# A change to a kernel

A Trainium2 kernel in raw Bass. Each change is traced through the code before it is run; then its result is given, and at the end why.

## The inputs

From the reference program:

~~~python
D_MODEL = 1024
BATCH = 1
SEQ = 512
DEPTH = 1
N_META = 16
BLOCK = 128
LEAD = BLOCK
FOX_HD = 64
FOX_HEADS = D_MODEL // FOX_HD
FOX_W = FOX_HEADS * FOX_HD
RET_HEADS = 4
RET_DK = D_MODEL // (2 * RET_HEADS)
RET_DV = 2 * RET_DK
RET_QK = RET_HEADS * RET_DK
RET_V = RET_HEADS * RET_DV
D_FF = ((8 * D_MODEL // 3 + 127) // 128) * 128
IN_SIZES = (FOX_W, FOX_W, FOX_W, FOX_HEADS, RET_QK, RET_QK, RET_V, RET_V, D_MODEL, D_MODEL)
N_IN = sum(IN_SIZES)
IN_SPLITS = [int(s) for s in np.cumsum(IN_SIZES)[:-1]]
EPS = 1e-6
GN_EPS = 1e-5
ROPE_BASE = 10000.0
FORGET_BIAS_INIT = 3.0
NEG = -1e30
_first_inputs = first_inputs
_narrow_inputs = first_inputs
DEPTH_2 = 2
GRID_W = 64
CTX_LEN = 256
HEAD_DIM = 64
NA_HEADS = 6
NA_WIN_R = 8
NA_WIN_C = 16
SG_GROUPS = 4
SG_CHUNK = 128
GQA_Q_HEADS = 6
GQA_KV_HEADS = 2
Q_BLOCK = 128
ROPE_THETA = 10000.0
D_A = NA_HEADS * HEAD_DIM
D_B = SG_GROUPS * HEAD_DIM
D_C = GQA_Q_HEADS * HEAD_DIM
D_MIX = D_A + D_B + D_C
N_MOD = 6
def setup_inputs(seed=0):
    out = dict(first_inputs(seed))
    for name, value in second_inputs(seed + 1).items():
        if name != "x":
            out[name + "_2"] = value
    return out
def setup_inputs(seed=0):
    import zlib
    import numpy as np
    out = dict(_drawn_inputs(seed))
    spreads = {}
    factors = {'b_mod_2': 4.01,
     'rpb_2': 34.637,
     'b_s_2': 35.327,
     'g_sgu_2': 39.426,
     'g_q_2': 8.0,
     'g_k_2': 8.0,
     'g_out_2': 8.0}
    for name, (base, spread) in spreads.items():
        noise = np.random.default_rng([zlib.crc32(name.encode()), seed]).standard_normal(out[name].shape)
        drawn = base * np.exp(spread * noise) if base else spread * noise
        out[name] = jnp.asarray(drawn.astype(out[name].dtype))
    for name, factor in factors.items():
        out[name] = (out[name] * factor).astype(out[name].dtype)
    return out
~~~

## The kernel

This version passes the check below. Parts that the changes do not touch are left out, as marked.

~~~python
import concourse.bass as bass
from concourse import mybir
import numpy as np
F32 = mybir.dt.float32
F32R = mybir.dt.float32r
BF16 = mybir.dt.bfloat16
U16 = mybir.dt.uint16
ACT = mybir.ActivationFunctionType
ALU = mybir.AluOpType
AX = mybir.AxisListType.X
D = 1024
KT = 8
# ... lines 13 to 15 left out
T1 = NMETA + TX
# ... lines 17 to 22 stand in the diff
VEC = {}
_n = 0
# ... lines 25 to 31 stand in the diff
MODS = [(l, m) for l in range(2) for m in range(24)]
# ... lines 33 to 37 left out
    def did(self, *keys):
        self.n += self.step
        for k in keys:
            self.at[k] = self.n
        return self.sem, self.step
    def here(self, key):
        self.at[key] = self.n
    def of(self, key):
        return self.sem, self.at[key] if self.known else 0
# ... lines 47 to 49 left out
    def then_inc(self, sem, step):
        return self
class Count:
# ... lines 53 to 56 left out
    def activation(self, *a, **k):
        return Counted()
# ... lines 59 to 70 left out
    def reciprocal(self, *a, **k):
        return Counted()
# ... lines 73 to 77 left out
        return Counted()
# ... lines 79 to 84 stand in the diff
        self.nc, self.A, self.out = nc, A, out
        self.order, self.bank_of, self.slot, self.before, self.opened = [], {}, {}, {}, {}
        self.mm = Signal(nc.alloc_semaphore("matmuls"))
# ... lines 88 to 90 left out
        self.dve = Signal(nc.alloc_semaphore("vector_results"))
# ... lines 92 to 98 left out
        self.PS = nc.alloc_psum_tensor("PS", [128, 8, 512], F32)
# ... lines 100 to 105 left out
        if key not in self.loads:
# ... lines 107 to 127 left out
        self.RS, p = at("RS", [128, 3, 528], F32, p)
        self.SM, p = at("SM", [128, 112], F32, p)
# ... lines 130 to 155 left out
        self.AG, p = at("AG", [128, 4, 4, 2], F32, p)
        self.AY, p = at("AY", [128, 2, 4, 4], F32, p)
# ... lines 158 to 231 left out
    def vec(self, name, k=0):
        a = VEC[name][0] + k
        return self.V[:, a:a + 1]
# ... lines 235 to 241 left out
    def psb(self, b, n=512, p=128):
        return self.PS[0:p, b, 0:n]
    def psb2(self, b, a, z, p=128):
        return self.PS[:, :, :].rearrange("p b n -> p (b n)")[0:p, b * 512 + a:b * 512 + z]
    def bank(self, key):
        return self.bank_of[key]
    def fence(self, name):
        return [(s, ("bar", name)) for s in (self.mm, self.act, self.dve, self.pool)]
    def plans(self):
        vec, mod = self.vec, self.mod
# ... lines 252 to 297 left out
    def fox_rs(self, which, m, i):
        n = FOX_CH[which][i][1]
        t = (self.RS, self.RS2)[fox_slot(which, m, i)]
        return t[:, 0, 0:n], t[:, 1, 0:n], self.RS[:, 2, 0:n]
    def qk_out(self, l, s, c):
        dst, nm, m, chs, g, mul = qk_item(l, s)
# ... lines 304 to 306 left out
    def qk_third(self, l, s, c):
        c0, n = self.norms[f"a{l}"].chunks[c]
        dst, nm, m, chs, g, mul = qk_item(l, s)
        t = {"QA": self.QA, "KA": self.KA, "QC": self.QC, "KC": self.KC}[dst]
        return t[:, m, c0 - 16:c0 - 16 + n]
    def zvar(self, l):
        return self.SM[:, 48:60].rearrange("p (i c) -> p i c", c=2)[:, 0:6 - 2 * l, 1]
# ... lines 314 to 316 left out
class Norm:
    def __init__(self, p, id, chunks, scale, bias, dst, off, XC, SQ, PA, ready, needs):
        self.id, self.chunks, self.scale, self.bias, self.dst, self.off = id, chunks, scale, bias, dst, off
        self.XC, self.SQ, self.PA, self.ready, self.needs, self.p = XC, SQ, PA, ready, needs, p
        self.rms = bias is None
        self.eps = 1e-6 / ALPHA ** 2 if id[0] in "bd" else 1e-6
    def n(self, i):
        return self.chunks[i][1]
# ... lines 325 to 342 left out
    def rs(self, i, j):
        a = 264 * (i % 2)
        return self.p.RS[:, j, a:a + self.n(i)]
# ... lines 346 to 365 left out
TWO = [(0, 264), (264, 264)]
LAT = [(16, 512)]
# ... lines 368 to 370 left out
FOX_CH = {"q": LAT, "k": TWO}
# ... lines 372 to 378 left out
QK_ITEMS = [("QC", "qc", 0, "gq", 0.125), ("QA", "qa", 0, None, 0.125), ("KC", "kc", 0, "gk", 1.0),
# ... lines 380 to 398 left out
def fox_before(which, m, i):
    n = FOX_ORDER.index((which, m, i)) - 2
    return FOX_ORDER[n] if n >= 0 else None
def stacked_fox(p, h):
    return [(p.act, ("sk_twice", h)), (p.pool, ("sq_low", h)), (p.pool, ("sk_low", h)), (p.dve, ("sk_low", h))]
def qk_item(l, s):
    dst, nm, m, g, mul = QK_ITEMS[s]
# ... lines 406 to 420 left out
def qk_means(l):
    return [(t, c) for s in range(14) for t, f, c in qk_steps(l, s) if f == "mean"]
# ... lines 423 to 447 left out
    for N in norms:
# ... lines 449 to 561 left out
    def __init__(self, n, h, i, half, blocks, ready, out, add=(), bias=None):
        self.n, self.h, self.i, self.half, self.blocks, self.ready = n, h, i, half, blocks, ready
        self.out, self.add, self.bias, self.hooks = out, add, bias, []
class FoxUnits:
    def __init__(self, p):
        self.p, self.id, self.l, self.Pb, self.PT, self.units = p, "fox", None, p.Pb, p.PT, []
# ... lines 568 to 588 left out
class LatentUnits:
    def __init__(self, p, l):
        self.p, self.id, self.l, self.Pb, self.PT, self.units = p, f"l{l}", l, p.PbA, p.PTA, []
        self.last, self.out_by = {}, {}
        nz = 6 - 2 * l
# ... lines 594 to 639 left out
class Engine:
# ... lines 641 to 655 left out
    def ahead(self):
        order, before = self.p.order, self.p.before
# ... lines 658 to 681 left out
class TensorE(Engine):
    def begin(self, e):
        super().begin(e)
        self.mark, self.bank, self.free, self.divided = self.p.mm, 0, [[] for _ in range(8)], False
        self.empty, self.held, self.closed, self.events = self.p.slot_numbers("base"), {}, set(), {}
        self.parts, self.turn = {}, {}
    def take(self, key, *freed, n=1, part=None):
        if self.divided:
            of = self.parts[part]
            b = of[self.turn[part] % len(of)]
            self.turn[part] += 1
        else:
            if n == 2 and self.bank % 2:
                self.bank += 1
            b = self.bank % 8
            self.bank = (b + n) % 8
        for i in range(b, b + n):
            for s, k in self.free[i]:
                self.e.wait_ge(*s.of(k))
            self.free[i] = []
        self.free[b] = list(freed)
        if n == 2:
            self.free[b + 1] = list(freed)
        self.p.bank_of[key] = b
        return b
# ... lines 707 to 711 left out
        self.divided, self.bank = False, 0
# ... lines 713 to 739 left out
    def lin(self, name, idx, kt, X, off, chunks, key, freed, ready=None, first=0):
# ... lines 741 to 755 left out
    def lin_tok(self, name, g, X, tiles, key, freed, ready=None):
# ... lines 757 to 775 left out
    def tile_item(self, name, idx, kt, X, off, at, key, freed, first, last, ready=None, start=0):
# ... lines 777 to 796 left out
    def step(self, what, *a):
# ... lines 798 to 846 left out
        elif what == "qk":
            l, s, first, last, c = a
            N = p.norms[f"a{l}"]
            dst, nm, m, chs, g, mul = qk_item(l, s)
# ... lines 851 to 884 left out
    def mean(self, N, i):
        p, e = self.p, self.e
        b = self.take(("mean", N.id, i), (p.act, ("mean", N.id, i)))
        for g in (0, 1):
            for k in range(4 * g, 4 * g + 4):
                for s, x in N.ready(i, k):
# ... lines 891 to 900 stand in the diff
    def centre(self, N, i):
        self.total(N, "mu", i, (self.p.dve, ("xs", N.id, i, 1)))
    def square(self, N, i):
# ... lines 904 to 906 left out
        b = self.take(("square", N.id, i), (p.act, ("square", N.id, i)))
        for g in (0, 1):
            e.wait_ge(*p.act.of(("sq", N.id, i, g)))
# ... lines 910 to 916 stand in the diff
        for c, (c0, n) in enumerate(chs):
            self.rope(p.PRM, p.rot(s, c), n, ("r", s, c), [(p.act, ("rot", s, c))])
    def rope(self, perm, src, n, key, ready):
        p, e = self.p, self.e
        b = self.take(("rope", *key), (p.dve, ("sin", *key)))
        for s, x in ready:
            e.wait_ge(*s.of(x))
        e.matmul(p.psb(b, n), perm, src, start=True, stop=True).then_inc(*p.mm.did(("rope", *key)))
    def features(self, src, tiles, cols, key, freed, ready=None):
# ... lines 926 to 968 left out
    def ret_out(self, u):
# ... lines 970 to 972 left out
        e.wait_ge(*p.dve.of(("rs", u)))
# ... lines 974 to 1008 left out
    def project(self, which, m, i, k0, k1):
# ... lines 1010 to 1017 left out
        if k0 == 0:
            self.half_bank = self.take(("pr", which, m, i), (p.act, ("pr", which, m, i)))
        for k in range(k0, k1):
            t = self.mm3(p.psb(self.half_bank, n), wh[:, k * 128:k * 128 + 128], wl[:, k * 128:k * 128 + 128],
# ... lines 1022 to 1025 left out
                self.finished(u)
# ... lines 1027 to 1033 stand in the diff
    def attention(self, A):
# ... lines 1035 to 1104 left out
    def head_mean(self, l, s, c):
# ... lines 1106 to 1112 stand in the diff
    def projections(self, l):
        p, e = self.p, self.e
        for s in range(3, 14):
            if s < 10:
                dst, nm, m, chs, g, mul = qk_item(l, s)
# ... lines 1118 to 1146 left out
            self.features(p.OT, tiles, (3, 4, 5, 6, 7, 0, 1, 2), ("of", l, ci), lambda f: (p.dve, ("of", l, ci, f)),
                          lambda f: [(p.scaled_by(f)[0], ("scaled", l, tiles[-1], p.scaled_by(f)[1]))])
# ... lines 1149 to 1160 left out
        self.run(p.sequences[3])
# ... lines 1162 to 1168 stand in the diff
        e.wait_ge(*p.w_arrived(i))
        if p.before[i] is not None:
            e.wait_ge(*p.mm.of(("w", p.before[i])))
# ... lines 1172 to 1189 left out
    def step(self, what, *a):
# ... lines 1191 to 1237 left out
        elif what == "qk":
            l, s, first, last, c = a
            dst, nm, m, chs, g, mul = qk_item(l, s)
            self.begin_tile(f"w2_{nm}", (l, m), 1024, first)
            e.wait_ge(*p.mm.of(("qk3", l, s, c)))
            e.activation(p.qk_third(l, s, c), p.psb(p.bank(("qk3", l, s, c)), 256), ACT.Copy,
                         scale=mul if g is None else 1.0).then_inc(
# ... lines 1245 to 1248 left out
    def mod_copy(self, n):
# ... lines 1250 to 1254 left out
        e.activation(p.MT[:, n % 2, :], p.psb(p.bank(("msum", n))), ACT.Copy).then_inc(
            *p.act.did(("msum", n)))
    def evacuate(self, N, kind, key, i):
        p, e = self.p, self.e
        x, before = self.partial_sum(N, kind, i)
        e.wait_ge(*p.mm.of((key, N.id, i)))
        if before:
            e.wait_ge(*p.mm.of(before))
        e.activation(N.PA[:, x, 0:N.n(i)], p.psb(p.bank((key, N.id, i)), N.n(i)), ACT.Copy, scale=32.0).then_inc(
            *p.act.did((key, N.id, i)))
    def squares(self, N, i):
        p, e = self.p, self.e
        for g in (0, 1):
            if N.rms:
# ... lines 1269 to 1271 left out
            else:
# ... lines 1273 to 1282 stand in the diff
        for s, x in N.needs:
            e.wait_ge(*s.of(x))
        for g in (0, 1):
            if N.rms:
                e.wait_ge(*p.dve.of(("xn", N.id, i, 4 * g + 3)))
            else:
                e.wait_ge(*p.dve.of(("xn", N.id, i, g)))
                for k in range(4 * g, 4 * g + 4):
                    e.activation(N.xc(i, k), N.xc(i, k), ACT.Identity, bias=N.bias(k, c),
                                 scale=N.scale(k, c)).then_inc(*p.act.did(("end", N.id, i, k)))
# ... lines 1293 to 1296 left out
    def silu(self, f, j, c):
        p, e = self.p, self.e
# ... lines 1299 to 1304 stand in the diff
        p, e = self.p, self.e
        ci = sum(1 for j0, nj in CH if j0 <= j) - 1
# ... lines 1307 to 1311 left out
    def rotated(self, s, c):
# ... lines 1313 to 1315 left out
        e.activation(p.rot(s, c), p.psb(p.bank(("rot", s, c)), n), ACT.Copy).then_inc(*p.act.did(("rot", s, c)))
    def retention(self):
# ... lines 1318 to 1328 left out
        for u in range(17):
            if u < 16 and u % 2 == 0:
                m = u // 2
                self.lin("w_rg", (m,))
# ... lines 1333 to 1338 stand in the diff
                h, i = divmod(u - 1, 4)
                e.wait_ge(*p.mm.of(("ro", u - 1)))
                e.wait_ge(*p.dve.of(("gstat", h, i)))
# ... lines 1342 to 1349 stand in the diff
        for i in range(1, n, 2):
            e.wait_ge(*p.mm.of((*key, i)))
            e.activation(dst[:, i, base:base + 256], p.psb(p.bank((*key, i)), 256), ACT.Copy).then_inc(
                *p.act.did((*key, i)))
    def fox(self):
# ... lines 1355 to 1358 left out
        for c, (c0, n) in enumerate(TWO):
            e.wait_ge(*p.mm.of(("ff", c)))
            e.activation(z[:, c0:c0 + n], p.psb(p.bank(("ff", c)), n, 16), ACT.Identity,
                         bias=p.vec("bf")[0:16]).then_inc(*p.act.did(("ff", c)))
# ... lines 1363 to 1368 stand in the diff
        self.project("q", 0, 0, 0, 8)
# ... lines 1370 to 1386 left out
        for f in range(8):
            e.wait_ge(*p.mm.of(("ya", f)))
            e.activation(p.YA[:, f, :], p.psb(p.bank(("ya", f))), ACT.Copy).then_inc(*p.act.did(("ya", f)))
# ... lines 1390 to 1397 left out
    def project(self, which, m, i, k0, k1):
# ... lines 1399 to 1410 left out
        e.activation(o, p.psb(p.bank(("pr", which, m, i)), n), ACT.Copy).then_inc(*p.act.did(("pr", which, m, i)))
        e.wait_ge(*p.act.of(("pr", which, m, i)))
        before = fox_before(which, m, i)
        if before:
            e.wait_ge(*p.mm.of(("ms", *before)))
        e.activation(p.SQT[:, fox_slot(which, m, i), 0:n], o, ACT.Square).then_inc(*p.act.did(("psq", which, m, i)))
        if i == len(chs) - 1:
            self.finished(self.half)
# ... lines 1419 to 1426 stand in the diff
        q, k = p.Q[r0:r0 + 64, m % 2, :], p.K[r0:r0 + 64, m % 2, :]
        o = 64 - r0
        e.wait_ge(*p.dve.of(("scale", "q", m, 0)))
        e.wait_ge(*p.dve.of(("scale", "k", m, 1)))
        if h >= 2:
            e.wait_ge(*p.mm.of(("a", "fox", 4 * h - 5)))
        e.activation(p.QS[r0:r0 + 64, s, :], q, ACT.Copy).then_inc(*p.act.did(("sq_high", h)))
# ... lines 1434 to 1439 stand in the diff
# ... lines 1440 to 1444 left out
    def exp(self, A, u):
# ... lines 1446 to 1452 left out
        e.activation(A.Pb[:, u % 3, 0:n], p.psb2(p.bank(("a", A.id, u)), 0, n), ACT.Exp,
                     bias=p.SM[:, u % 4:u % 4 + 1], accum_out=p.SM[:, 4 + u % 4:5 + u % 4]).then_inc(
# ... lines 1455 to 1487 left out
    def mix(self):
        p, e = self.p, self.e
        for br, (wg, wo, Y, S, G) in enumerate((("w_ga", "w_of", p.YAs, p.YA, p.GT),
# ... lines 1491 to 1493 left out
            for m in range(8):
                self.lin(wg, (m,))
                self.lin(wo, (m,))
# ... lines 1497 to 1502 stand in the diff
# ... lines 1503 to 1508 left out
    def projections(self, l):
        p, e = self.p, self.e
        for s in range(3, 14):
            if s < 10:
                dst, nm, m, chs, g, mul = qk_item(l, s)
# ... lines 1514 to 1519 left out
            if s < 10:
                for c, (c0, n) in enumerate(chs):
                    e.wait_ge(*p.mm.of(("qk", l, s, c)))
                    e.activation(p.qk_out(l, s, c), p.psb(p.bank(("qk", l, s, c)), n), ACT.Copy,
                                 scale=mul if g is None else 1.0).then_inc(*p.act.did(("qk", l, s, c)))
            elif s < 12:
                self.values_out(p.VA, ("va", l, s - 10), 6, (s - 10) * 256)
            else:
# ... lines 1528 to 1533 stand in the diff
# ... lines 1534 to 1537 left out
    def head_square(self, l, s, c):
# ... lines 1539 to 1541 left out
        before = qk_before(l, s, c)
        if before:
# ... lines 1544 to 1552 stand in the diff
        nq = 768 - 256 * l
        n = HEADS.index(h)
# ... lines 1555 to 1568 left out
        e.activation(p.KSA[o:o + 64, s, :], k, ACT.Copy).then_inc(*p.act.did(("sk_twice", l, h)))
# ... lines 1570 to 1577 stand in the diff
        A = p.latent_units[l]
# ... lines 1579 to 1582 left out
        e.activation(p.SQ3[:, 0:z - a], p.OT[:, i, a:z], ACT.Square,
                     accum_out=p.SM[:, 32 + 6 * g + i:33 + 6 * g + i]).then_inc(*p.act.did(("gsq", l, i, g)))
# ... lines 1585 to 1591 stand in the diff
        e.wait_ge(*p.dve.of(("grecip", l, 6)))
        e.activation(o, o, ACT.Copy, scale=p.SM[:, 72 + 6 * g + i:73 + 6 * g + i]).then_inc(
# ... lines 1594 to 1601 left out
    def output(self, l):
        p, e = self.p, self.e
        nz = 6 - 2 * l
# ... lines 1605 to 1608 left out
        for ci in (1, 0) if l == 0 else (0,):
            c0, n = QS[l][ci]
            for f in (3, 4, 5, 6, 7, 0, 1, 2):
                e.wait_ge(*p.mm.of(("of", l, ci, f)))
                e.activation(p.O[0][:, f, c0 - 16:c0 - 16 + n], p.psb(p.bank(("of", l, ci, f)), n), ACT.Copy,
                             scale=p.vec(f"gout{l}", f)).then_inc(*p.act.did(("of_high", l, ci, f)))
    def program(self, e):
        self.begin(e)
        p = self.p
        e.dma_start(p.V[:, :], p.A["vec"]).then_inc(*p.const_in.did())
        e.dma_start(p.CF[:, :, :], p.A["cf"]).then_inc(*p.const_in.did())
# ... lines 1620 to 1625 stand in the diff
        self.fox()
# ... lines 1627 to 1633 left out
class VectorE(Engine):
    def begin(self, e):
        super().begin(e)
        self.mark = self.p.dve
# ... lines 1638 to 1711 left out
    def mod_turn(self, n):
# ... lines 1713 to 1715 left out
        for j, (l, m) in enumerate(self.mod_tiles(n)):
            other, x = (ALU.mult, 1.0 / ALPHA) if m // 8 in (2, 5) else (ALU.add, 1.0 if m // 8 in (1, 4) else 0.0)
            e.tensor_scalar(p.MOD[:, l, m, :], p.psb2(b, 2 * j, 2 * j + 2), p.vec(f"bmod{l}", m), x, ALU.add,
                            other).then_inc(*p.dve.did(("mod", l, m)))
# ... lines 1720 to 1727 stand in the diff
        e.wait_ge(*dve.of((*key, 2)))
        e.scalar_tensor_tensor(y, t, 1.5 * mul, y, ALU.add, ALU.mult).then_inc(*dve.did((*key, 3)))
        e.wait_ge(*dve.of((*key, 3)))
    def centre(self, N, i):
# ... lines 1732 to 1734 left out
        for g in (0, 1):
            e.tensor_tensor(N.xc4(i, g), N.h4(i, g), N.wide(p.psb(b, N.n(i)), i), ALU.subtract).then_inc(
                *p.dve.did(("xs", N.id, i, g)))
    def root_norm(self, N, i):
        p, e = self.p, self.e
        x, y, t = (N.rs(i, j) for j in range(3))
# ... lines 1741 to 1747 stand in the diff
        if N.rms:
            for k in range(8):
                e.scalar_tensor_tensor(N.xc(i, k), N.h(i, k), N.scale(k, 0), y, ALU.mult, ALU.mult).then_inc(
                    *p.dve.did(("xn", N.id, i, k)))
        else:
            for g in (0, 1):
                e.tensor_tensor(N.xc4(i, g), N.xc4(i, g), N.wide(y, i), ALU.mult).then_inc(
                    *p.dve.did(("xn", N.id, i, g)))
# ... lines 1756 to 1759 left out
    def gated(self, f, j, c):
# ... lines 1761 to 1764 left out
        e.tensor_tensor(x, x, p.psb(p.bank(("fb", f.tag, j, c)), f.chunks[c][1]), ALU.mult).then_inc(
# ... lines 1766 to 1799 left out
    def rope(self, n, col, sin, rt, key, ready):
# ... lines 1801 to 1804 left out
        e.tensor_tensor(rt, p.psb(p.bank(("rope", *key)), n), sin[:, 1, col:col + n], ALU.mult).then_inc(
# ... lines 1806 to 1811 left out
    def values_out(self, dst, key, n, base, meta=False):
        p, e = self.p, self.e
        for i in range(0, n, 2):
            rows = NMETA if meta and i == 0 else 128
            e.wait_ge(*p.mm.of((*key, i)))
            e.tensor_copy(dst[0:rows, i, base:base + 256], p.psb(p.bank((*key, i)), 256, rows)).then_inc(
# ... lines 1818 to 1846 left out
    def ret_scores(self, u):
# ... lines 1848 to 1850 left out
        e.wait_ge(*p.mm.of(("rs", u)))
# ... lines 1852 to 1858 left out
        e.tensor_tensor(p.SS[0:NMETA, u % 2, 4, :], p.psb2(b, 512, 640, NMETA), p.DT[0:NMETA, h, a:a + 128],
                        ALU.mult).then_inc(*p.dve.did(("rs", u)))
    def ret_norm(self, u):
# ... lines 1862 to 1864 left out
        e.bn_stats(p.ST[:, u % 4, 0:6], p.psb(p.bank(("ro", u)), 256)).then_inc(*p.dve.did(("gstat", h, i)))
        e.wait_ge(*p.dve.of(("gstat", h, i)))
        e.bn_aggr(p.AG[:, h, i, :], p.ST[:, u % 4, 0:6]).then_inc(*p.dve.did(("gaggr", h, i)))
        if i < 3:
# ... lines 1869 to 1876 stand in the diff
            e.tensor_scalar(yt, yt, p.AG[:, h, j, 0:1], y[:, j:j + 1], ALU.subtract, ALU.mult).then_inc(
                *p.dve.did(("gn", h, j)))
    def fox(self):
# ... lines 1880 to 1887 left out
        e.wait_ge(*p.act.of("ln"))
        e.wait_ge(*dve.of("f2"))
        e.reciprocal(u_, u_).then_inc(*dve.did("f3"))
# ... lines 1891 to 1931 left out
    def fox_step(self, m, f, *a):
        if f == "project":
# ... lines 1934 to 1941 stand in the diff
            self.stack(2 * m + a[0])
# ... lines 1943 to 1949 left out
    def project(self, which, m, i, k0, k1):
        if i == 0 and k0 == 0:
            self.half = self.get("w_f" + which, (m,), 1024)
        if k1 == 8 and i == len(FOX_CH[which]) - 1:
            self.finished(self.half)
    def root(self, which, m, i):
        p, e = self.p, self.e
        x, r, y = p.fox_rs(which, m, i)
        e.wait_ge(*p.mm.of(("ms", which, m, i)))
        before = fox_before(which, m, i)
        if before:
# ... lines 1961 to 1971 stand in the diff
        o = p.fox_raw(which, m, i)
        e.wait_ge(*p.pool.of(("refined", which, m, i)))
        e.scalar_tensor_tensor(o, o, p.vec("f" + which), r, ALU.mult, ALU.mult).then_inc(
            *p.dve.did(("scale", which, m, i)))
# ... lines 1976 to 1983 left out
    def maximum(self, A, u):
# ... lines 1985 to 1990 left out
        if d.bias is not None:
            e.wait_ge(*p.pool.of(("bias", A.id, d.h)))
            e.tensor_tensor(p.psb2(b, 0, 512), p.psb2(b, 0, 512), d.bias, ALU.add).then_inc(
# ... lines 1994 to 1997 left out
        e.tensor_reduce(p.SM[:, u % 4:u % 4 + 1], p.psb2(b, 0, d.n), AX, ALU.max, negate=True).then_inc(
            *p.dve.did(("max", A.id, u)))
    def sums(self, A, u):
# ... lines 2001 to 2004 left out
        e.reciprocal(p.SM[:, 8 + 2 * (u % 4):9 + 2 * (u % 4)], p.SM[:, 4 + u % 4:5 + u % 4]).then_inc(
            *p.dve.did(("rc", A.id, u)))
    def outputs(self, A, u):
# ... lines 2008 to 2011 left out
        e.tensor_scalar(d.out, p.psb2(p.bank(("c", A.id, u)), 64 * d.half, 64 * d.half + 64),
                        p.SM[:, 8 + 2 * (u % 4):9 + 2 * (u % 4)], None, ALU.mult).then_inc(*p.dve.did(("o", A.id, u)))
# ... lines 2014 to 2034 left out
        for br, (wg, wo, Y, S, G) in enumerate((("w_ga", "w_of", p.YAs, p.YA, p.GT),
                                                ("w_gb", "w_or", p.YBs, p.YB, p.GT2))):
# ... lines 2037 to 2050 left out
                e.tensor_tensor(p.M1[:, m, :], p.M1[:, m, :], g, ALU.add).then_inc(*p.dve.did(("both", br, m)))
# ... lines 2052 to 2056 left out
    def projections(self, l):
        p, e = self.p, self.e
        for s in range(3, 14):
            if s < 10:
                dst, nm, m, chs, g, mul = qk_item(l, s)
# ... lines 2062 to 2070 left out
    def tick(self, l, s):
        p = self.p
        for t, f, c in qk_steps(l, s):
            if f == "mean":
                self.head_mean(l, t, c)
            elif f == "scale":
# ... lines 2077 to 2082 left out
                self.rope_add(p.qk_out(l, t, c), p.RTA[:, 0, 0:512], ("x", l, t))
    def head_mean(self, l, s, c):
        p, e = self.p, self.e
        n = qk_item(l, s)[3][c][1]
        e.wait_ge(*p.mm.of(("hm", l, s, c)))
        e.tensor_scalar(p.RS[:, 0, 0:n], p.psb(p.bank(("hm", l, s, c)), n), 1e-6, None, ALU.add).then_inc(
            *p.dve.did(("hm", l, s, c)))
    def head_rms(self, l, s, c):
        p, e = self.p, self.e
# ... lines 2092 to 2098 stand in the diff
        p, e = self.p, self.e
# ... lines 2100 to 2117 left out
    def gate_norm(self, l):
        p, e = self.p, self.e
        nz = 6 - 2 * l
        for i in range(nz):
            st = p.SM[:, 32 + 6 * (i % 2):38 + 6 * (i % 2)]
            e.bn_stats(st, p.ZV[:, i, :]).then_inc(*p.dve.did(("zst", l, i)))
            e.wait_ge(*p.dve.of(("zst", l, i)))
# ... lines 2125 to 2132 stand in the diff
        e.tensor_scalar(zv, zv, p.SM[:, 48 + 2 * i:49 + 2 * i], p.SM[:, 60 + i:61 + i], ALU.subtract,
                        ALU.mult).then_inc(*p.dve.did(("zs", l, i)))
    def gating(self, l, i):
# ... lines 2136 to 2138 left out
        for g in range(4):
            e.scalar_tensor_tensor(p.OT[:, i, 384 + g * 64:448 + g * 64], p.psb2(b, g * 64, g * 64 + 64),
                                   p.vec(f"bs{l}", g), p.ZU[:, i, g * 64:g * 64 + 64], ALU.add,
                                   ALU.mult).then_inc(*p.dve.did(("zg", l, i, g)))
    def group_root(self, l, a, z):
        p, e = self.p, self.e
        nz = 6 - 2 * l
        for g in range(a // 6, z // 6):
            x = p.SM[:, 32 + 6 * g:32 + 6 * g + nz]
            e.wait_ge(*p.act.of(("gsq", l, nz - 1, g)))
# ... lines 2149 to 2155 stand in the diff
        self.fence(f"qkv{l}")
# ... lines 2157 to 2159 left out
    def output(self, l):
        p, e = self.p, self.e
        nz = 6 - 2 * l
        self.group_root(l, 0, 6)
        for i in range(nz):
            o = p.OT[:, i, 0:384]
            e.tensor_scalar(o, o, p.SM[:, 72 + i:73 + i], None, ALU.mult).then_inc(*p.dve.did(("scaled", l, i, 0)))
# ... lines 2167 to 2170 left out
                e.scalar_tensor_tensor(p.O[1][:, f, c0 - 16:c0 - 16 + n], p.psb(p.bank(("of", l, ci, f)), n),
                                       p.vec(f"gout{l}", f), p.O[0][:, f, c0 - 16:c0 - 16 + n].bitcast(F32),
                                       ALU.mult, ALU.subtract).then_inc(*p.dve.did(("of", l, ci, f)))
    def program(self, e):
# ... lines 2175 to 2179 left out
        e.tensor_copy(p.SC[:, :, 0:2], p.SM[:, 80:96].rearrange("p (k c) -> p k c", c=2)).then_inc(*p.dve.did("c"))
# ... lines 2181 to 2190 left out
class PoolE(Engine):
    def begin(self, e):
        super().begin(e)
        self.mark = self.p.pool
# ... lines 2195 to 2258 left out
    def fox_step(self, m, f, *a):
        if f == "refine":
            self.refine(a[0], m, a[1])
        elif f == "stack":
            self.stack(2 * m + a[0])
    def refine(self, which, m, i):
        p, e = self.p, self.e
# ... lines 2266 to 2272 stand in the diff
        e.tensor_tensor(y, y, x, ALU.mult).then_inc(*p.pool.did((*k, 1)))
        e.wait_ge(*p.pool.of((*k, 1)))
        e.tensor_scalar(y, y, -0.5 * mul, 1.5 * mul, ALU.mult, ALU.add).then_inc(*p.pool.did((*k, 2)))
        e.wait_ge(*p.pool.of((*k, 2)))
        e.tensor_tensor(r, r, y, ALU.mult).then_inc(*p.pool.did(("refined", which, m, i)))
# ... lines 2278 to 2350 left out
    def bias_add(self, A, h):
# ... lines 2352 to 2356 left out
        e.tensor_tensor(b, b, p.BM[:, :], ALU.add).then_inc(*p.pool.did(("bias", A.id, h)))
# ... lines 2358 to 2363 left out
    def group_scale(self, l, i):
# ... lines 2365 to 2368 left out
        e.tensor_scalar(o, o, p.SM[:, 78 + i:79 + i], None, ALU.mult).then_inc(*p.pool.did(("scaled", l, i, 1)))
# ... lines 2370 to 2473 left out
def _layout(i):
# ... lines 2475 to 2526 left out
    v = np.zeros((128, NVEC), np.float32)
    def put(name, arr):
        s, n = VEC[name]
        v[:, s:s + n] = arr
    pick = np.zeros((128, 2), np.float32)
# ... lines 2532 to 2537 stand in the diff
    put("bgate", cols(i["b_gate"][0]))
    put("retgn", cols(i["ret_gn"][0]))
    put("fq", np.tile(i["fox_q_norm"][0], 2)[:, None])
    put("fk", np.tile(i["fox_k_norm"][0], 2)[:, None])
    put("bf", np.pad(i["b_forget"][0], (0, 112))[:, None])
    put("c", np.stack([cols(i["c_2"][0]), cols(i["c_ctx_2"])], 2).reshape(128, 16))
    for l in range(2):
        put(f"bmod{l}", cols(i["b_mod_2"][l]))
        put(f"gq{l}", np.tile(i["g_q_2"][l], 2)[:, None])
        put(f"gk{l}", np.tile(i["g_k_2"][l], 2)[:, None])
# ... lines 2548 to 2566 left out
~~~

## The check

Each version is built for the chip and then run in the instruction-level simulator with its race detector on. The run must end, and the outputs must be finite and agree with the reference within bounds. A version can fail by a data race, a semaphore race, a deadlock, NaN or inf, wrong values, a read of memory that it has not written, or a refusal by the build. The simulator fills memory that was never written with NaN and refuses most reads of bytes that still belong to an earlier tile. The race detector takes semaphore waits and drains, with what follows from them, as order. Queue order serves between TensorE's matmuls and transposes, except in the row-tile case below; on another engine it does not order a compute instruction's write after an earlier compute instruction's read, whatever the distance. It also counts as data races, when nothing orders them, two engines on one PSUM bank and 32-partition quadrant, reads included; two matmuls from different row tiles of one tiling mode into one bank and quadrant; and two Pool instructions in which different Q7 cores both read or both write the same 16 partitions, the cores being counted from each operand's start partition. A wait on an engine's compute instruction covers its earlier compute instructions. Most reads of SBUF or PSUM bytes last written under another tensor's name are refused, padding included.

## Change 1, to the kernel above

~~~diff
--- before.py
+++ after.py
@@ -17,6 +17,7 @@
 NFF = 22
 CH = [(0, 8), (8, 7), (15, 7)]
 ALPHA = (2 * 2) ** 0.25
+EPS = [1e-6, 1e-6 / ALPHA ** 2, 1e-5, 0.0]
 BASE = 16512
 TOP = 188256
 NW, AHEAD = 4, 1
@@ -25,7 +26,8 @@
 for _name, _w in [("ffn1", 8), ("mix", 8), ("ffn2", 8), ("bgate", 16), ("retgn", 8), ("fq", 1), ("fk", 1),
                   ("bf", 1), ("c", 16), ("bmod0", 48), ("bmod1", 48), ("gq0", 1), ("gk0", 1), ("gq1", 1),
                   ("gk1", 1), ("gout0", 8), ("gout1", 8), ("ln1g0", 8), ("ln1g1", 8), ("ln1b0", 8),
-                  ("ln1b1", 8), ("ln2g0", 8), ("ln2g1", 8), ("ln2b0", 8), ("ln2b1", 8), ("bs0", 4), ("bs1", 4), ("sum", 2)]:
+                  ("ln1b1", 8), ("ln2g0", 8), ("ln2g1", 8), ("ln2b0", 8), ("ln2b1", 8), ("bs0", 4), ("bs1", 4), ("sum", 2),
+                  ("eps", 4)]:
     VEC[_name] = (_n, _w)
     _n += _w
 NVEC = _n
@@ -79,6 +81,8 @@
     def dma_start(self, *a, **k):
         return Counted()
     def wait_ge(self, *a, **k):
+        return None
+    def preload_act_table_set(self, *a):
         return None
 class Shared:
     def __init__(self, nc, A, out):
@@ -891,10 +895,10 @@
                     e.wait_ge(*s.of(x))
             x = self.quarter_sums(b, lambda k: N.h(i, 4 * g + k), g, N.n(i))
         x.then_inc(*p.mm.did(("mean", N.id, i)))
-    def total(self, N, kind, i, freed):
+    def total(self, N, kind, i, *freed):
         p, e = self.p, self.e
         x, before = self.partial_sum(N, kind, i)
-        b = self.take((kind, N.id, i), freed)
+        b = self.take((kind, N.id, i), *freed)
         e.wait_ge(*p.act.of(("mean" if kind == "mu" else "square", N.id, i)))
         e.matmul(p.psb(b, N.n(i)), p.ONES, N.PA[:, x, 0:N.n(i)], start=True, stop=True).then_inc(
             *p.mm.did((kind, N.id, i)))
@@ -910,7 +914,7 @@
             x = self.quarter_sums(b, lambda k: N.sq4(i, g)[:, k, :], g, N.n(i))
         x.then_inc(*p.mm.did(("square", N.id, i)))
     def root_sum(self, N, i):
-        self.total(N, "var", i, (self.p.dve, ("eps", N.id, i)))
+        self.total(N, "var", i, (self.p.dve, ("eps", N.id, i)), (self.p.act, ("guess", N.id, i, "ln")))
     def ret_turn(self, s):
         p = self.p
         nm, m, chs = ret_item(s)
@@ -1027,7 +1031,7 @@
     def root(self, which, m, i):
         p, e = self.p, self.e
         n = FOX_CH[which][i][1]
-        b = self.take(("ms", which, m, i), (p.dve, ("ms", which, m, i)))
+        b = self.take(("ms", which, m, i), (p.dve, ("ms", which, m, i)), (p.act, ("mguess", which, m, i, "ln")))
         e.wait_ge(*p.act.of(("psq", which, m, i)))
         e.matmul(p.psb(b, n), p.BLK, p.SQT[:, fox_slot(which, m, i), 0:n], start=True, stop=True).then_inc(
             *p.mm.did(("ms", which, m, i)))
@@ -1106,7 +1110,7 @@
         p, e = self.p, self.e
         o = qk_item(l, s)
         c0, n = o[3][c]
-        b = self.take(("hm", l, s, c), (p.dve, ("hm", l, s, c)))
+        b = self.take(("hm", l, s, c), (p.dve, ("hm", l, s, c)), (p.act, ("hguess", l, s, c, "ln")))
         e.wait_ge(*p.act.of(("hsq", l, s, c)))
         e.matmul(p.psb(b, n), p.BLK, p.SQA[:, qk_slot(l, s, c), 0:n], start=True, stop=True).then_inc(
             *p.mm.did(("hm", l, s, c)))
@@ -1162,7 +1166,7 @@
 class ScalarE(Engine):
     def begin(self, e):
         super().begin(e)
-        self.mark = self.p.act
+        self.mark, self.logs, self.row = self.p.act, False, {}
     def split(self, i):
         p, e = self.p, self.e
         cols = p.order[i][2]
@@ -1273,10 +1277,23 @@
                 e.wait_ge(*p.dve.of(("xs", N.id, i, g)))
             e.activation(N.sq4(i, g), N.h4(i, g) if N.rms else N.xc4(i, g), ACT.Square).then_inc(
                 *p.act.did(("sq", N.id, i, g)))
+    def log_tables(self):
+        if not self.logs:
+            self.e.preload_act_table_set("natural_log_exp_and_others")
+            self.logs = True
+    def guess(self, y, x, eps, key):
+        e, act = self.e, self.p.act
+        self.log_tables()
+        e.activation(y, x, ACT.Ln, bias=self.p.vec("eps", EPS.index(eps))).then_inc(*act.did((*key, "ln")))
+        e.wait_ge(*act.of((*key, "ln")))
+        e.activation(y, y, ACT.Exp, scale=-0.5).then_inc(*act.did(key))
     def root_norm(self, N, i):
         p, e = self.p, self.e
-        e.wait_ge(*p.dve.of(("eps", N.id, i)))
-        e.activation(N.rs(i, 1), N.rs(i, 0), ACT.Sqrt).then_inc(*p.act.did(("sqrt", N.id, i)))
+        e.wait_ge(*p.mm.of(("var", N.id, i)))
+        if i % 2 in self.row:
+            e.wait_ge(*p.dve.of(self.row[i % 2]))
+        self.row[i % 2] = ("xn", N.id, i, 7 if N.rms else 1)
+        self.guess(N.rs(i, 1), p.psb(p.bank(("var", N.id, i)), N.n(i)), N.eps, ("guess", N.id, i))
     def apply(self, N, i):
         p, e = self.p, self.e
         c = N.cond(i)
@@ -1299,6 +1316,7 @@
         e.wait_ge(*p.mm.of(("fa", f.tag, j, c)))
         if j:
             e.wait_ge(*p.pool.of(("hid", f.tag, j - 1, c)))
+        self.logs = False
         e.activation(f.tm(c), p.psb(p.bank(("fa", f.tag, j, c)), f.chunks[c][1]), ACT.Silu).then_inc(
             *p.act.did(("silu", f.tag, j, c)))
     def hidden_high(self, f, j, c):
@@ -1333,6 +1351,7 @@
                 if u == 0:
                     self.fence("rot")
                 e.wait_ge(*p.mm.of(("rg", m, 0)))
+                self.logs = False
                 e.activation(p.SG[:, m, :], p.psb(p.bank(("rg", m, 0))), ACT.Silu).then_inc(
                     *p.act.did(("rg", m)))
             if u >= 1:
@@ -1342,8 +1361,8 @@
                 e.activation(p.YT[:, i, h * 256:h * 256 + 256], p.psb(p.bank(("ro", u - 1)), 256), ACT.Copy).then_inc(
                     *p.act.did(("ro", u - 1)))
                 if i == 3:
-                    e.wait_ge(*p.dve.of(("geps", h)))
-                    e.activation(p.AY[:, 0, h, :], p.AG[:, h, :, 1], ACT.Sqrt).then_inc(*p.act.did(("gsqrt", h)))
+                    e.wait_ge(*p.dve.of(("gaggr", h, i)))
+                    self.guess(p.AY[:, 0, h, :], p.AG[:, h, :, 1], 1e-5, ("gguess", h))
         self.bar("yb")
     def values_out(self, dst, key, n, base, meta=False):
         p, e = self.p, self.e
@@ -1363,6 +1382,7 @@
         e.wait_ge(*p.act.of(("ff", 1)))
         e.activation(az, z, ACT.Abs).then_inc(*p.act.did("abs"))
         e.wait_ge(*p.act.of("abs"))
+        self.log_tables()
         e.activation(az, az, ACT.Exp, scale=-1.0).then_inc(*p.act.did("eabs"))
         e.wait_ge(*p.dve.of("f1"))
         e.activation(r_, u_, ACT.Ln).then_inc(*p.act.did("ln"))
@@ -1419,8 +1439,11 @@
     def root(self, which, m, i):
         p, e = self.p, self.e
         x, r, y = p.fox_rs(which, m, i)
-        e.wait_ge(*p.dve.of(("ms", which, m, i)))
-        e.activation(r, x, ACT.Sqrt).then_inc(*p.act.did(("msqrt", which, m, i)))
+        e.wait_ge(*p.mm.of(("ms", which, m, i)))
+        before = fox_before(which, m, i)
+        if before:
+            e.wait_ge(*p.dve.of(("scale", *before)))
+        self.guess(r, p.psb(p.bank(("ms", which, m, i)), FOX_CH[which][i][1]), 1e-6, ("mguess", which, m, i))
     def stack(self, h):
         p, e = self.p, self.e
         m, r0, s = h // 2, 64 * (h % 2), h % 2
@@ -1434,6 +1457,7 @@
         e.activation(p.KS[r0:r0 + 64, s, :], k, ACT.Copy).then_inc(*p.act.did(("sk_high", h)))
         e.activation(p.KS[o:o + 64, s, :], k, ACT.Copy).then_inc(*p.act.did(("sk_twice", h)))
     def attention(self, A):
+        self.log_tables()
         for u in range(len(A.units) + 3):
             if u < len(A.units):
                 for hook in A.units[u].hooks:
@@ -1497,6 +1521,7 @@
                 e.wait_ge(*p.mm.of(("gate", br, m, 0)))
                 if m >= 2:
                     e.wait_ge(*p.dve.of(("branch" if br == 0 else "both", br, m - 2)))
+                self.logs = False
                 e.activation(G[:, m % 2, :], p.psb(p.bank(("gate", br, m, 0))), ACT.Sigmoid,
                              bias=p.vec("bgate", 8 * br + m)).then_inc(*p.act.did(("gate", br, m)))
                 if br:
@@ -1528,6 +1553,7 @@
                 dst = (p.ZU, p.ZV)[s - 12]
                 for i in range(6 - 2 * l):
                     e.wait_ge(*p.mm.of(("z", l, s - 12, i)))
+                    self.logs = False
                     e.activation(dst[:, i, :], p.psb(p.bank(("z", l, s - 12, i)), 256), ACT.Gelu_apprx_tanh).then_inc(
                         *p.act.did(("z", l, s - 12, i)))
         self.bar(f"qkv{l}")
@@ -1544,9 +1570,10 @@
             e.wait_ge(*p.mm.of(("hm", *before)))
         e.activation(p.SQA[:, qk_slot(l, s, c), 0:n], p.qk_out(l, s, c), ACT.Square).then_inc(
             *p.act.did(("hsq", l, s, c)))
-        e.wait_ge(*p.dve.of(("hm", l, s, c)))
-        x, r, y = (p.RS[:, j, 0:n] for j in range(3))
-        e.activation(r, x, ACT.Sqrt).then_inc(*p.act.did(("hsqrt", l, s, c)))
+        e.wait_ge(*p.mm.of(("hm", l, s, c)))
+        if qk_means(l).index((s, c)) > 0:
+            e.wait_ge(*p.dve.of(("hs", l, *qk_means(l)[qk_means(l).index((s, c)) - 1])))
+        self.guess(p.RS[:, 1, 0:n], p.psb(p.bank(("hm", l, s, c)), n), 1e-6, ("hguess", l, s, c))
     def latent_stack(self, l, h):
         p, e = self.p, self.e
         hh, r0 = h % 6, 64 * (h % 2)
@@ -1570,8 +1597,8 @@
     def gate_root(self, l):
         p, e = self.p, self.e
         nz = 6 - 2 * l
-        e.wait_ge(*p.dve.of(("zeps", l)))
-        e.activation(p.SM[:, 60:60 + nz], p.zvar(l), ACT.Sqrt).then_inc(*p.act.did(("zsqrt", l)))
+        e.wait_ge(*p.dve.of(("zag", l, nz - 1)))
+        self.guess(p.SM[:, 60:60 + nz], p.zvar(l), 1e-6, ("zguess", l))
     def group_squares(self, l, i, g):
         p, e = self.p, self.e
         a, z = GR[g]
@@ -1585,7 +1612,7 @@
     def group_root(self, l, a, z):
         p, e = self.p, self.e
         e.wait_ge(*p.dve.of(("groot", l, a)))
-        e.activation(p.SM[:, 72 + a:72 + z], p.SM[:, 32 + a:32 + z], ACT.Sqrt).then_inc(*p.act.did(("gsqrt", l, a)))
+        self.guess(p.SM[:, 72 + a:72 + z], p.SM[:, 32 + a:32 + z], 0.0, ("ggroup", l, a))
     def group_scale(self, l, i, g):
         p, e = self.p, self.e
         o = p.OT[:, i, GR[g][0]:GR[g][1]]
@@ -1620,6 +1647,7 @@
         e.dma_start(p.CB[:, :, :], p.A["cb"]).then_inc(*p.const_in.did("all"))
         c0 = VEC["c"][0]
         e.wait_ge(*p.const_in.of("all"))
+        self.logs = False
         e.activation(p.SM[:, 80:96], p.V[:, c0:c0 + 16], ACT.Silu).then_inc(*p.act.did("c"))
         self.run(p.sequences[0])
         self.retention()
@@ -1720,8 +1748,6 @@
     def newton(self, x, y, t, ready, mul, key):
         e, dve = self.e, self.p.dve
         e.wait_ge(*ready)
-        e.reciprocal(y, y).then_inc(*dve.did((*key, 0)))
-        e.wait_ge(*dve.of((*key, 0)))
         e.tensor_tensor(t, y, y, ALU.mult).then_inc(*dve.did((*key, 1)))
         e.wait_ge(*dve.of((*key, 1)))
         e.scalar_tensor_tensor(t, t, -0.5 * mul, x, ALU.mult, ALU.mult).then_inc(*dve.did((*key, 2)))
@@ -1741,7 +1767,8 @@
         e.wait_ge(*p.mm.of(("var", N.id, i)))
         e.tensor_scalar(x, p.psb(p.bank(("var", N.id, i)), N.n(i)), N.eps, None, ALU.add).then_inc(
             *p.dve.did(("eps", N.id, i)))
-        self.newton(x, y, t, p.act.of(("sqrt", N.id, i)), 1.0, ("rsqrt", N.id, i))
+        e.wait_ge(*p.dve.of(("eps", N.id, i)))
+        self.newton(x, y, t, p.act.of(("guess", N.id, i)), 1.0, ("rsqrt", N.id, i))
     def apply(self, N, i):
         p, e = self.p, self.e
         y = N.rs(i, 1)
@@ -1869,8 +1896,9 @@
             return
         var, y, w = p.AG[:, h, :, 1], p.AY[:, 0, h, :], p.AY[:, 1, h, :]
         e.wait_ge(*p.dve.of(("gaggr", h, i)))
+        e.wait_ge(*p.act.of(("gguess", h)))
         e.tensor_scalar(var, var, 1e-5, None, ALU.add).then_inc(*p.dve.did(("geps", h)))
-        self.newton(var, y, w, p.act.of(("gsqrt", h)), 1.0, ("grsqrt", h))
+        self.newton(var, y, w, p.dve.of(("geps", h)), 1.0, ("grsqrt", h))
         e.wait_ge(*p.act.of(("ro", u)))
         for j in range(4):
             yt = p.YT[:, j, h * 256:h * 256 + 256]
@@ -1934,8 +1962,6 @@
             self.project(a[0], m, *a[1:])
         elif f == "root":
             self.root(a[0], m, a[1])
-        elif f == "refine":
-            self.refine(a[0], m, a[1])
         elif f == "scale":
             self.head_scale(a[0], m, a[1])
         elif f == "stack":
@@ -1961,11 +1987,6 @@
             e.wait_ge(*p.dve.of(("scale", *before)))
         e.tensor_scalar(x, p.psb(p.bank(("ms", which, m, i)), FOX_CH[which][i][1]), 1e-6, None, ALU.add).then_inc(
             *p.dve.did(("ms", which, m, i)))
-    def refine(self, which, m, i):
-        p, e = self.p, self.e
-        x, r, y = p.fox_rs(which, m, i)
-        e.wait_ge(*p.act.of(("msqrt", which, m, i)))
-        e.reciprocal(r, r).then_inc(*p.dve.did(("mrecip", which, m, i)))
     def head_scale(self, which, m, i):
         p, e = self.p, self.e
         x, r, y = p.fox_rs(which, m, i)
@@ -2092,7 +2113,8 @@
         dst, nm, m, chs, g, mul = qk_item(l, s)
         n = chs[c][1]
         x, r, y = (p.RS[:, j, 0:n] for j in range(3))
-        self.newton(x, r, y, p.act.of(("hsqrt", l, s, c)), mul, ("hrsqrt", l, s, c))
+        e.wait_ge(*p.dve.of(("hm", l, s, c)))
+        self.newton(x, r, y, p.act.of(("hguess", l, s, c)), mul, ("hrsqrt", l, s, c))
         o = p.qk_out(l, s, c)
         e.scalar_tensor_tensor(o, o, p.vec(f"{g}{l}"), r, ALU.mult, ALU.mult).then_inc(*p.dve.did(("hs", l, s, c)))
     def latent_stack(self, l, h):
@@ -2125,8 +2147,9 @@
             e.bn_aggr(p.SM[:, 48 + 2 * i:50 + 2 * i], st).then_inc(*p.dve.did(("zag", l, i)))
         var = p.zvar(l)
         e.wait_ge(*p.dve.of(("zag", l, nz - 1)))
+        e.wait_ge(*p.act.of(("zguess", l)))
         e.tensor_scalar(var, var, 1e-6, None, ALU.add).then_inc(*p.dve.did(("zeps", l)))
-        self.newton(var, p.SM[:, 60:60 + nz], p.SM[:, 66:66 + nz], p.act.of(("zsqrt", l)), 1.0, ("zrsqrt", l))
+        self.newton(var, p.SM[:, 60:60 + nz], p.SM[:, 66:66 + nz], p.dve.of(("zeps", l)), 1.0, ("zrsqrt", l))
     def gate_scale(self, l, i):
         p, e = self.p, self.e
         zv = p.ZV[:, i, :]
@@ -2149,7 +2172,7 @@
             e.tensor_scalar(x, x, 1.0 / (GR[g][1] - GR[g][0]), 1e-6, ALU.mult, ALU.add).then_inc(
                 *p.dve.did(("groot", l, a)))
         self.newton(p.SM[:, 32 + a:32 + z], p.SM[:, 72 + a:72 + z], p.SM[:, 50 + a:50 + z],
-                    p.act.of(("gsqrt", l, a)), 1.0, ("gr", l, a))
+                    p.act.of(("ggroup", l, a)), 1.0, ("gr", l, a))
         p.dve.here(("grecip", l, a))
     def latent_attention(self, l):
         p = self.p
@@ -2266,7 +2289,8 @@
         mul = 0.125 if which == "q" else 1.0
         x, r, y = p.fox_rs(which, m, i)
         k = ("refine", which, m, i)
-        e.wait_ge(*p.dve.of(("mrecip", which, m, i)))
+        e.wait_ge(*p.dve.of(("ms", which, m, i)))
+        e.wait_ge(*p.act.of(("mguess", which, m, i)))
         e.wait_ge(*p.pool.so_far())
         e.tensor_tensor(y, r, r, ALU.mult).then_inc(*p.pool.did((*k, 0)))
         e.wait_ge(*p.pool.of((*k, 0)))
@@ -2532,6 +2556,7 @@
     for c in (0, 1):
         pick[c::32, c] = 1.0
     put("sum", pick)
+    put("eps", np.broadcast_to(np.array(EPS, np.float32), (128, 4)))
     put("ffn1", cols(i["norm_ffn1"][0]))
     put("mix", cols(i["norm_mix"][0]))
     put("ffn2", cols(i["norm_ffn2"][0]))
~~~

### Trace

1. Hunks in diff order.
- `EPS` list of four; `VEC` gains `("eps", 4)`, so `NVEC` grows by 4 columns; the counting stub gains `preload_act_table_set`.
- `total` takes `*freed`. The `var`, `ms` and `hm` banks each now have a DVE and an ACT release key.
- ScalarE gains `logs`, `row`, `log_tables` and `guess`. `root_norm` reads the PSUM bank of `("var", ...)` and writes `N.rs(i, 1)`.
- `self.logs = False` stands before the Silu, Sigmoid and Gelu calls. `log_tables()` stands before the forget-gate Exp and in `attention`.
- Retention: ACT waits on `gaggr` and emits `gguess`. Fox `root` reads the `ms` bank. The head root reads the `hm` bank. `gate_root` and `group_root` use `guess` on SM columns.
- `newton` loses its reciprocal. DVE `root_norm`, `ret_norm`, `head_rms` and `gate_norm` get changed waits. Fox `refine` on DVE goes. Pool `refine` waits on `ms` and `mguess`.
- Host side: `put("eps", ...)`.

2. Does `EPS.index(eps)` always find its value? `N.eps` is `1e-6 / ALPHA ** 2` or `1e-6`, and both are computed by the same expressions as list items 1 and 0. The literals `1e-5` and `0.0` are items 2 and 3. The `put` broadcasts (4,) to (128, 4), which matches the width. `V` is loaded before `const_in.of("all")`, on which ACT waits at the start of its program. The bias is therefore a written [128,1] column. The growth is 16 bytes per partition; the allocation line of `V` is left out.

3. Is the guess the right number? Ln gives ln(x + eps), and Exp with scale -0.5 gives (x + eps)^-0.5. Newton then computes t = y*y, t = -0.5*mul*t*x and y*(t + 1.5*mul), with y already an inverse root, so the dropped reciprocal is consistent. For the groups, x already carries 1e-6 from the `groot` instruction, hence eps 0.0. Retention and gate add eps on DVE only after ACT has read the bare variance. The values agree.

4. Is the table set sound? The Trainium skill's ScalarE page says `natural_log_exp_and_others` holds exp and ln, with copy, identity and abs-like fillers in every set. It also says that the back end places a load before any activation that needs one. Nothing here changes values.

5. In-place SM and AG updates. In `gate_norm`, DVE waits on `("zguess", l)` before it overwrites `var`. That key is the Exp increment, later than the Ln that read `var`. ACT waits on `("zag", l, nz - 1)` first; for l = 0 that is `zag` 5. In `ret_norm`, with h = 0 and i = 3, ACT waits on `("gaggr", 0, 3)` and DVE waits on `("gguess", 0)` before `geps`. Both newtons then wait on their own eps write. This closes, with no cycle: ACT needs only `gaggr`/`zag`, which come before DVE's wait.

6. SBUF destinations in RS. For `root_norm` i = 0, `row` is empty on the first trip. On a later norm with i = 0, ACT waits on that slot's earlier `("xn", ..., 7)` or `("xn", ..., 1)`, the last DVE reader of `y`. i = 1 is in the other 264 columns; i = 2, where it exists, shares i = 0's slot and waits on that slot's earlier `xn` too. The needed xn depends on the earlier guess, which ACT has already issued, so there is no cycle. Fox waits on `("scale", *before)`, two items back, the last reader of that RS/RS2 slot. Heads wait on the previous `hs`. These close.

7. Fox Pool refine used to reach `x` through DVE's reciprocal. It now waits on `dve ("ms", ...)`, which writes `x`, and on `act ("mguess", ...)`, which writes `r`. Both operands are covered.

8. Bank release: `take` for `var` stores `(dve, eps)` and `(act, (guess, ..., "ln"))`. The next taker of that bank waits for both reads. TensorE does not overwrite under either reader.

9. What orders the two readers against each other? Before the change, ACT waited on `dve.of(("eps", N.id, i))` and read SBUF only. Now ACT runs:
`e.wait_ge(*p.mm.of(("var", N.id, i)))`, possibly the `row` wait, then Ln from `p.psb(p.bank(("var", N.id, i)), N.n(i))`.
DVE runs:
`e.wait_ge(*p.mm.of(("var", N.id, i)))`, then `e.tensor_scalar(x, p.psb(p.bank(("var", N.id, i)), N.n(i)), N.eps, ...)`.
Take the first norm, i = 0: one matmul into bank b, 264 columns for a chunk of `TWO`, on 128 partitions and so four quadrants. It raises `mm` to one value, and both engines wait for that same value. ACT's `row` holds nothing. DVE's wait on `guess` stands after its PSUM read, and ACT has no wait on `eps` at all.

10. Could an earlier wait order them? On later trips, ACT's `row` wait covers an older `xn`, which precedes this DVE `eps`, so it says nothing of it. DVE's own wait on the matmul implies only what TensorE waited for, namely ACT's `mean`/`square` evacuation, issued before the Ln. No path runs from Ln to `tensor_scalar` or back. The Trainium skill's PSUM page states that ScalarE and VectorE on one bank and quadrant collide even when both only read, and the check counts that pair as a race.

11. The same pair elsewhere. Fox: DVE `root` waits on `mm ("ms", ...)` and `scale` of before, then reads the `ms` bank; ACT waits on exactly those two and reads the same bank. Heads: DVE `head_mean` waits on `mm ("hm", l, s, c)` and reads; ACT waits on the same matmul and on the previous `hs`, then reads. Neither orders the other. The gate, retention and group roots read SBUF, so they are not in this class.

12. Weighing. Nothing printed points to a build refusal or a deadlock, and the arithmetic holds. The fault in steps 9 to 11 is missing order on every schedule, present from the first norm's variance and repeated in each norm, fox root and head root. The forecast is a race report for ACT's Ln and DVE's eps add on one PSUM bank.

Verdict before the run: it fails with a data race (chance of passing: 4 in 100).

### Result

The version failed with a data race.

~~~text
PsumBankConflict: PSUM bank conflict (core 0): Activation READ(PS) and the earlier DVE READ(PS) both use PSUM bank 3, partitions 0-31, and nothing orders them: the earlier instruction is DVE instruction #9 and engine Activation is only synchronized with DVE instructions through #2.
Prior Instruction I-36797 : DVE TensorScalarPtr wait:S[matmuls]>=7 out=[dt.float32@r_RS_58_set:[[1584, 128], [1, 264]]] in=[dt.float32@PS_set+1536:[[4096, 128], [1, 264]], 0.000001] op0=AluOpType.add reverse0=False op1=AluOpType.bypass reverse1=False apply_transpose=False is_tensor_scalar_addr=False is_scalar_tensor_tensor=False is_tensor_tensor_scan=False negate_second_output=False  update:S[vector_results]++1
Current Instruction I-2325 : ACT Activation out=[dt.float32@r_RS_58_set+528:[[1584, 128], [1, 264]]] in=[dt.float32@PS_set+1536:[[4096, 128], [1, 264]], dt.float32@r_V_53_set+257:[[261, 128], [1, 1]], 1, 0] func=ActivationFunctionType.Ln  update:S[scalar_results]++1
~~~

## Trying a fix

Steps 9 to 11 already name it. The message's bank 3 is the `var` bank: ACT's Ln, synchronized with DVE only through #2, is not ordered against DVE #9, the add of 0.000001. A repair needs one reader behind the other in norm, fox and head roots; ACT's dropped `eps`, `ms` and `hm` waits supply that.

~~~diff
--- before.py
+++ after.py
@@ -1291,4 +1291,5 @@
         p, e = self.p, self.e
         e.wait_ge(*p.mm.of(("var", N.id, i)))
+        e.wait_ge(*p.dve.of(("eps", N.id, i)))
         if i % 2 in self.row:
             e.wait_ge(*p.dve.of(self.row[i % 2]))
@@ -1444,4 +1445,5 @@
         if before:
             e.wait_ge(*p.dve.of(("scale", *before)))
+        e.wait_ge(*p.dve.of(("ms", which, m, i)))
         self.guess(r, p.psb(p.bank(("ms", which, m, i)), FOX_CH[which][i][1]), 1e-6, ("mguess", which, m, i))
     def stack(self, h):
@@ -1574,4 +1576,5 @@
         if qk_means(l).index((s, c)) > 0:
             e.wait_ge(*p.dve.of(("hs", l, *qk_means(l)[qk_means(l).index((s, c)) - 1])))
+        e.wait_ge(*p.dve.of(("hm", l, s, c)))
         self.guess(p.RS[:, 1, 0:n], p.psb(p.bank(("hm", l, s, c)), n), 1e-6, ("hguess", l, s, c))
     def latent_stack(self, l, h):
~~~

Each Ln now starts after DVE's read of the same bank has completed, and both release keys still hold the bank until both reads are done. DVE issues each add before it waits for that guess, and ACT waited for these same adds before the change, so the three waits bring no cycle of their own. The remaining risk is the later bank release through ACT, whose surrounding order is partly left out, and the accuracy of Ln and Exp with one Newton step. Both look small. Chance of passing: 85 in 100.

The patched version passed the check.

The run confirms that the three added ACT waits remove the reported race and bring no deadlock or wrong value; the patched version was not run on a chip. It is a cure: each `var`, `ms` and `hm` bank is read by DVE, then by ACT. ACT's matmul waits and release keys stay. One run tested all three waits together, so none is proven alone.

## Why change 1 failed

Two engines that read one PSUM bank and quadrant need an order between them: the check states it, and the Trainium skill's PSUM page agrees. Before the change DVE alone read these banks, and ACT's Sqrt took the SBUF copy. By that page, overlapping reads on a chip raise `PSUM_COLLISION` and mostly return wrong data, so the failing version could give wrong results on a chip; it was not run on one.

The trace in hindsight. The forecast was right. Step 9 decided it, and step 11 extended it to `ms` and `hm`, where the patched version adds the same order. One side statement is false: step 10 says that DVE's matmul wait "implies only what TensorE waited for, namely ACT's `mean`/`square` evacuation". `take` also waits on every key in `self.free[i]`; those belong to earlier holders of the bank, so the conclusion stands. Step 6 closes the RS reuse between phases though the fences around them are left out; in the patched version ACT's waits on DVE's adds also cover DVE's earlier reads there. The passing run reports no fault in that reuse, the table switches or the dropped reciprocal, in the simulator only.

To carry over. When a change makes a second engine read a PSUM result directly, check that one of the two reads is ordered after the other, by a wait or by what follows from other waits; a shared wait on the matmul and two release keys on the bank do not order the two reads.
